# A change to a kernel

A Trainium2 kernel in Tile for eight cores. Each change is traced through the code before it is run; then its result is given, and at the end why.

## The inputs

From the reference program:

~~~python
D_MODEL = 1024
BATCH = 1
SEQ = 1024
DEPTH = 2
GRID_W = 64
CTX_LEN = 256
N_MIXERS = 2
D_FF = 4 * D_MODEL
N_MOD = 6
NORM_EPS = 1e-6
MLA_HEADS = 8
MLA_NOPE = 128
MLA_ROPE = 64
MLA_V = 128
MLA_Q_RANK = 384
MLA_KV_RANK = 256
ROPE_BASE = 10000.0
Q_BLOCK = 128
GLA_HEADS = 4
GLA_DK = D_MODEL // 2 // GLA_HEADS
GLA_DV = D_MODEL // GLA_HEADS
GLA_GATE_RANK = 16
GLA_TAU = 16.0
GLA_CHUNK = 64
kernel_name = 'hybrid_mla_gla_diffusion_trunk'
_drawn_inputs = setup_float32
def setup_float32(seed: int = 0) -> dict:
    key = jax.random.key(0)
    ks = jax.random.split(key, 32)
    D = D_MODEL
    n_a = (DEPTH + N_MIXERS - 1) // N_MIXERS
    n_b = DEPTH // N_MIXERS
    def nrm(k, shape, scale):
        return jax.random.normal(k, shape, jnp.float32) * scale
    return {
        'x': nrm(ks[0], (BATCH, SEQ, D), 1.0),
        'c': nrm(ks[1], (BATCH, D), 1.0),
        'ctx': nrm(ks[2], (BATCH, CTX_LEN, D), 1.0),
        'c_ctx': nrm(ks[3], (D,), 1.0),
        'ada_w': nrm(ks[4], (DEPTH, D, N_MOD * D), 0.5 * D ** -0.5),
        'ada_b': nrm(ks[5], (DEPTH, N_MOD * D), 0.02),
        'norm_g': 1.0 + nrm(ks[6], (DEPTH, 4, D), 0.02),
        'mlp_w1': nrm(ks[7], (DEPTH, D, D_FF), D ** -0.5),
        'mlp_w2': nrm(ks[8], (DEPTH, D_FF, D), D_FF ** -0.5),
        'mla_w_dq': nrm(ks[9], (n_a, D, MLA_Q_RANK), D ** -0.5),
        'mla_g_q': 1.0 + nrm(ks[10], (n_a, MLA_Q_RANK), 0.02),
        'mla_w_uq': nrm(ks[11], (n_a, MLA_Q_RANK, MLA_HEADS * (MLA_NOPE + MLA_ROPE)), MLA_Q_RANK ** -0.5),
        'mla_w_dkv': nrm(ks[12], (n_a, D, MLA_KV_RANK + MLA_ROPE), D ** -0.5),
        'mla_g_kv': 1.0 + nrm(ks[13], (n_a, MLA_KV_RANK), 0.02),
        'mla_w_ukv': nrm(ks[14], (n_a, MLA_KV_RANK, MLA_HEADS * (MLA_NOPE + MLA_V)), MLA_KV_RANK ** -0.5),
        'mla_w_o': nrm(ks[15], (n_a, MLA_HEADS * MLA_V, D), (MLA_HEADS * MLA_V) ** -0.5),
        'gla_w_q': nrm(ks[16], (n_b, D, GLA_HEADS * GLA_DK), D ** -0.5),
        'gla_w_k': nrm(ks[17], (n_b, D, GLA_HEADS * GLA_DK), D ** -0.5),
        'gla_w_v': nrm(ks[18], (n_b, D, GLA_HEADS * GLA_DV), D ** -0.5),
        'gla_w_r': nrm(ks[19], (n_b, D, GLA_HEADS * GLA_DV), D ** -0.5),
        'gla_w_gate1': nrm(ks[20], (n_b, 2, D, GLA_GATE_RANK), D ** -0.5),
        'gla_w_gate2': nrm(ks[21], (n_b, 2, GLA_GATE_RANK, GLA_HEADS * GLA_DK), GLA_GATE_RANK ** -0.5),
        'gla_b_gate': nrm(ks[22], (n_b, 2, GLA_HEADS * GLA_DK), 0.1),
        'gla_g_o': 1.0 + nrm(ks[23], (n_b, GLA_DV), 0.02),
        'gla_w_o': nrm(ks[24], (n_b, GLA_HEADS * GLA_DV, D), (GLA_HEADS * GLA_DV) ** -0.5),
    }
def setup_float32(seed=0):
    import zlib
    import numpy as np
    out = dict(_drawn_inputs(seed))
    spreads = {}
    factors = {'norm_g': 2.887, 'mla_g_q': 8.0, 'mla_g_kv': 6.382, 'gla_b_gate': 3.213, 'gla_g_o': 8.0}
    for name, (base, spread) in spreads.items():
        noise = np.random.default_rng([zlib.crc32(name.encode()), seed]).standard_normal(out[name].shape)
        drawn = base * np.exp(spread * noise) if base else spread * noise
        out[name] = jnp.asarray(drawn.astype(out[name].dtype))
    for name, factor in factors.items():
        out[name] = (out[name] * factor).astype(out[name].dtype)
    return out
def setup_inputs():
    return {k: jnp.asarray(v).astype(jnp.bfloat16) for k, v in setup_float32(0).items()}
~~~

## The kernel

This version passes the check below. Parts that the changes do not touch are left out, as marked.

~~~python
import contextlib
import numpy as np
import ml_dtypes
import concourse.bass as bass
from concourse import mybir
from concourse.libnrt import PhysicalAddress, get_dma_mask_from_physical, logical_to_physical_core_id
A8 = ("core_a", "core_b", "hbm")
bf = mybir.dt.bfloat16
f32 = mybir.dt.float32
u16 = mybir.dt.uint16
f16 = mybir.dt.float16
AF = mybir.ActivationFunctionType
Op = mybir.AluOpType
AX = mybir.AxisListType
GROUPS = [list(range(8))]
EPS = 1e-6
SC = (128 + 64) ** -0.5
def input_shard_spec():
    return {
        "x": (None, A8, None),
        "ctx": (None, A8, None),
        "ada_w": (None, None, A8),
        "ada_b": (None, A8),
        "mlp_w1": (None, None, A8),
        "mlp_w2": (None, A8, None),
        "mla_w_uq": (None, None, A8),
        "mla_w_ukv": (None, None, A8),
    }
def _consts():
    ident = np.eye(128, dtype=np.float32)
    ones = np.ones((128, 128), np.float32)
# ... lines 32 to 52 left out
def kernel(tc, ins, outs):
    nc = tc.nc
    V, A, G, T, SP = nc.vector, nc.scalar, nc.gpsimd, nc.tensor, nc.sync
# ... lines 56 to 60 left out
    SYNC = mybir.DependencyInfo(mybir.DependencyClass.Sync, mybir.DependencyReason.DATA)
    pid = SP.partition_id()
    def load(dst, src, after=None):
        i = SP.dma_start(out=dst, in_=src)
        if after is not None:
            tc.add_manual_dep(i.ins, after.ins.name, SYNC, reason="load order")
        return i
    def xchg(o, i, pat, kind):
        with tc.collective(replica_groups=GROUPS, shared_outs=[o], sems=1) as cc:
            (r,) = cc.sems
            inc = cc.remote_dma_broadcast_einops(o, i, remote_sem=r, **{kind: pat})
            cc.wait_inc(r, inc, acquire=[o])
    def mm(o, pairs):
        n = len(pairs)
        for idx, (l, r) in enumerate(pairs):
            last = T.matmul(o, lhsT=l, rhs=r, start=(idx == 0), stop=(idx == n - 1))
        return last
    with tc.sbuf_pool(name="wts", bufs=1) as W, tc.sbuf_pool(name="act", bufs=1) as P:
        ca = P.tile([128, 640], bf, name="ca")
        mpool = tc.sbuf_pool(name="mla", bufs=1, reuse_waits="tile")
        MP = mpool.__enter__()
        xl = MP.tile([128, 1024], bf, name="xl")
        xc = MP.tile([32, 1024], bf, name="xc")
        vecs = MP.tile([128, 128], bf, name="vecs")
        V.memset(vecs[:], 0.0)
        vc0 = MP.tile([16, 128], bf, name="vc0")
# ... lines 87 to 90 left out
        A.dma_start(out=vc0[8:16, :], in_=ins["c_ctx"][:].rearrange("(k p) -> k p", p=128))
        A.dma_start(out=vecs[16:80, :], in_=ins["norm_g"][:, :, :].rearrange("d n (k p) -> (d n k) p", p=128))
        A.dma_start(out=vecs[80:92, :], in_=ins["ada_b"][:, :].rearrange("d (k p) -> (d k) p", p=128))
        A.dma_start(out=vecs[92:95, :], in_=ins["mla_g_q"][0].rearrange("(k p) -> k p", p=128))
        A.dma_start(out=vecs[95:97, :], in_=ins["mla_g_kv"][0].rearrange("(k p) -> k p", p=128))
        A.dma_start(out=vecs[97:99, :], in_=ins["gla_g_o"][0].rearrange("(k p) -> k p", p=128))
        A.preload_act_table_set("natural_log_exp_and_others")
        ada = [W.tile([128, 8, 1024], bf, name="ada0", tag="w16", bufs=4)]
        def load_ada(t, d, after=None):
            src = ins["ada_w"][d].rearrange("(k p) c -> p k c", p=128)
            for q in range(4):
                load(t[:, 2 * q:2 * q + 2, 0:768], src[:, 2 * q:2 * q + 2, :], after)
        load_ada(ada[0], 0)
        wdkv = W.tile([128, 8, 512], bf, name="wdkv", tag="w8a", bufs=2)
        wdq = W.tile([128, 8, 512], bf, name="wdq", tag="w8a", bufs=2)
        load(wdkv[:, :, 0:320], ins["mla_w_dkv"][0].rearrange("(k p) c -> p k c", p=128))
        csk = P.tile([128, 160], f16, name="csk")
        load(csk[:, 0:128], cs_d[:, bass.ds(pid * 128, 128)])
        load(csk[:, 128:160], cs_d[:, 1024:1056])
        wukv = W.tile([128, 2, 256], bf, name="wukv")
        wuq = W.tile([128, 3, 256], bf, name="wuq")
        idf = P.tile([128, 128], f32, name="idf")
        idh = P.tile([128, 128], f16, name="idh")
        mgb = P.tile([128, 1024], f16, name="mgb")
        ident, ones, dup = ca[:, 0:128], ca[:, 128:256], ca[:, 256:384]
        eps = P.tile([128, 1], f32, name="eps")
        V.memset(eps[:], EPS)
        epsd = P.tile([128, 1], f32, name="epsd")
        V.memset(epsd[:], EPS / 256.0)
        oms = []
        for e_ in (18, 9, 10):
            om = P.tile([128, 128], bf, name=f"om{e_}")
            V.memset(om[:], 2.0 ** -e_)
            oms.append(om)
        one = P.tile([128, 1], f32, name="one")
        V.memset(one[:], 1.0)
        c80 = P.tile([128, 1], f32, name="c80")
        V.memset(c80[:], 80.0)
        def swap_cols(t_, base, kk):
            for b in range(4):
                G.tensor_copy(out=t_[:, 0:kk, base + 64 + 16 * b: base + 80 + 16 * b],
                              in_=t_[:, 0:kk, base + 16 * (b ^ 1): base + 16 * (b ^ 1) + 16])
        swap_cols(wdkv, 256, 8)
        V.tensor_copy(out=idf[:], in_=ident)
        V.tensor_copy(out=idh[:], in_=ident)
        xT = P.tile([128, 8, 160], f32, name="xT")
        vT = P.tile([128, 128], f32, name="vT")
        scT = P.tile([128, 8, 2], bf, name="scT")
        hT = P.tile([128, 8, 160], f16, name="hT")
        sq = P.tile([128, 8, 160], bf, name="sq")
        yq = P.tile([128, 8, 160], bf, name="yq")
        xy = P.tile([128, 8, 160], bf, name="xy")
        xS = P.tile([128, 8, 160], f16, name="xS")
        Sxx = P.tile([128, 160], f32, name="Sxx")
        tmp = P.tile([128, 8, 160], f16, name="tmp", tag="yg", bufs=2)
        mods = [None, None]
        def ada_mm(d, adat, psp):
            ps = psp.tile([128, 512], f32, name="b")
            for k in range(8):
                for j in range(6):
                    T.matmul(ps[:, 2 * j:2 * j + 2], lhsT=adat[:, k, j * 128:(j + 1) * 128], rhs=scT[:, k, :],
                             start=(k == 0 and j == 0), stop=(k == 7), skip_group_check=True)
            return ps
        def ada_loc(d, ps):
            mloc = P.tile([128, 6, 2], f32, name=f"mloc{d}")
            ml_i = V.tensor_tensor(out=mloc[:], in0=ps[:, 0:12].rearrange("p (j v) -> p j v", v=2),
                            in1=vT[:, 80 + 6 * d:86 + 6 * d].unsqueeze(2).to_broadcast([128, 6, 2]), op=Op.add)
            return mloc, ml_i
        def make_mod(d, mloc):
            M = P.tile([128, 8, 12], f32, name=f"M{d}")
# ... lines 161 to 163 left out
            def g(n):
                o = 16 + d * 32 + n * 8
                return vT[:, o:o + 8].unsqueeze(2).to_broadcast([128, 8, 2])
            for nm, sl, n, add in (("s1", 1, 0, 1.0), ("g1", 2, 1, 0.0), ("s2", 4, 2, 1.0), ("g2", 5, 3, 0.0)):
                t_ = P.tile([128, 8, 2], f32, name=f"{nm}_{d}")
# ... lines 169 to 174 left out
        def rstd_from(psp, sqs, n, inv, dt=f32, div=1.0, fill=None, keep=None):
            ps = psp.tile([128, 512], f32, name="b")
# ... lines 177 to 180 left out
            r = MP.tile([128, 160], f32, name="rstd", bufs=2)
# ... lines 182 to 187 left out
            rh = P.tile([128, 160], f16, name="rstdh", bufs=2)
            A.activation(out=rh[:, 0:n], in_=r[:, 0:n], func=AF.Exp, scale=-0.5)
            return rh
        def spread(src, n, mul=1.0):
            t_ = P.tile([128, 8, 160], f16, name="spread", bufs=3)
            G.tensor_scalar(out=t_[:, :, 0:128], in0=src[:, :, 0:1].to_broadcast([128, 8, 128]), scalar1=mul, scalar2=1.0,
                            op0=Op.mult, op1=Op.mult)
            if n > 128:
                G.tensor_scalar(out=t_[:, :, 128:160], in0=src[:, :, 1:2].to_broadcast([128, 8, 32]), scalar1=mul, scalar2=1.0,
                                op0=Op.mult, op1=Op.mult)
            return t_
        def post_part(ys, GB, SB, yg, ygs, n):
            for c0, nch, y in ys:
                c1 = c0 + nch
                A.activation(out=sq[:, c0:c1, 0:n], in_=y, func=AF.Square)
                V.tensor_tensor(out=yg[:, c0:c1, 0:n], in0=y, in1=GB[:, c0:c1, 0:n], op=Op.mult)
                if c1 == 8:
                    V.tensor_tensor(out=yq[:, c0:c1, 0:n], in0=yg[:, c0:c1, 0:n], in1=yg[:, c0:c1, 0:n], op=Op.mult)
                (V if c0 else G).tensor_tensor(out=xy[:, c0:c1, 0:n], in0=yg[:, c0:c1, 0:n], in1=xT[:, c0:c1, 0:n], op=Op.mult)
                if c1 < 8:
                    A.activation(out=yq[:, c0:c1, 0:n], in_=yg[:, c0:c1, 0:n], func=AF.Square)
                G.tensor_tensor(out=ygs[:, c0:c1, 0:n], in0=yg[:, c0:c1, 0:n], in1=SB[:, c0:c1, 0:n], op=Op.mult)
        last_h, last_e = [], []
        def resid(bank, wbank, groups, yg, ygs, BB, n, nw, mid=None):
            def wm(rhs, k):
                o = wbank()
                w = rhs.shape[1] * (rhs.shape[2] if len(rhs.shape) > 2 else 1)
                for _ in range(k):
                    T.matmul(o[:, 0:w], lhsT=ident, rhs=rhs, start=True, stop=True)
# ... lines 217 to 230 left out
            rh = P.tile([128, 160], f16, name="rstdh", bufs=2)
            r2 = P.tile([128, 160], f16, name="rstdh", bufs=2)
            t_ = P.tile([128, 160], f32, name="ssum", bufs=1)[:, 0:n]
# ... lines 234 to 236 left out
            def bc(v, a, b):
                return v[:, 0:n].unsqueeze(1).to_broadcast([128, b - a, n])
            def by_r(a, b):
                return V.tensor_tensor(out=ygs[:, a:b, 0:n], in0=ygs[:, a:b, 0:n], in1=bc(rh, a, b), op=Op.mult)
            def add_x(a, b):
                return V.tensor_tensor(out=ygs[:, a:b, 0:n], in0=ygs[:, a:b, 0:n], in1=xS[:, a:b, 0:n], op=Op.add)
            def by_r2(a):
                return V.tensor_tensor(out=ygs[:, a:a + 2, 0:n], in0=ygs[:, a:a + 2, 0:n], in1=bc(r2, a, a + 2), op=Op.mult)
            def to_h(a):
                i = V.tensor_tensor(out=hT[:, a:a + 2, 0:n], in0=ygs[:, a:a + 2, 0:n], in1=BB[:, a:a + 2, 0:n], op=Op.add)
                if nw or a < 4:
                    wm(hT[:, a:a + 2, 0:n], 3)
                return i
            tp = [t_, pst[2][:, 0:n], pst[1][:, 0:n], Sxx[:, 0:n], rh[:, 0:n]]
            def tt(o, a, b, op):
                return V.tensor_tensor(out=o, in0=a, in1=b, op=op)
            def norm2():
                i = V.tensor_scalar(out=t_, in0=t_, scalar1=EPS, scalar2=None, op0=Op.max)
                A.activation(out=t_, in_=t_, func=AF.Ln)
                last_e.append(A.activation(out=r2[:, 0:n], in_=t_, func=AF.Exp, scale=-0.5))
                wm(r2[:, 0:n], 4)
                return i
# ... lines 259 to 268 left out
            if nw:
                wm(hT[:, 6:8, 0:n], nw)
            def add_xT(k, after=lh, square=True):
                a = 4 * (k % 2)
                b = a + 4
                with tc.issue_after(after.ins):
                    if k < 2:
                        return V.tensor_tensor(out=yg[:, a:b, 0:n], in0=yg[:, a:b, 0:n], in1=bc(rh, a, b), op=Op.mult)
                    i = V.tensor_tensor(out=xT[:, a:b, 0:n], in0=xT[:, a:b, 0:n], in1=yg[:, a:b, 0:n], op=Op.add)
                if square:
                    A.activation(out=sq[:, a:b, 0:n], in_=xT[:, a:b, 0:n], func=AF.Square)
                return i
            return add_xT
        def sum_xx(pb, n):
            mm(pb[:, 0:n], [(ones, sq[:, c, 0:n]) for c in range(8)])
            A.activation(out=Sxx[:, 0:n], in_=pb[:, 0:n], func=AF.Identity, scale=1 / 1024, bias=eps[:, 0:1])
        def warm(psp, rhs, n, name="b", bufs=None):
            ps = psp.tile([128, 512], f32, name=name) if bufs is None else psp.tile([128, 512], f32, name=name, bufs=bufs)
            w = 1
            for d_ in rhs.shape[1:]:
                w *= d_
            for _ in range(n):
                T.matmul(ps[:, 0:w], lhsT=ident, rhs=rhs, start=True, stop=True)
        BANKS = [(0, 3), (3, 3), (6, 2)]
        wo = W.tile([128, 8, 1024], bf, name="wo", tag="w16", bufs=4)
        ada1 = W.tile([128, 8, 1024], bf, name="ada1", tag="w16", bufs=4)
        wm0 = W.tile([128, 8192], bf, name="wm0", tag="w16", bufs=4)
        w1 = wm0[:, 0:4096].rearrange("p (k c) -> p k c", k=8)
        w2 = wm0[:, 4096:8192].rearrange("p (k c) -> p k c", k=4)
        orv = P.tile([128, 8, 160], bf, name="orv")
        if True:
            csq = MP.tile([128, 1280], f16, name="csq")
            qT = MP.tile([128, 1280], f16, name="qT")
            qrT = MP.tile([128, 1280], f16, name="qrT")
            KT = MP.tile([128, 1280], f16, name="KT")
            Vt = MP.tile([128, 10, 128], bf, name="Vt")
            ckr = MP.tile([128, 8, 3, 160], f16, name="ckr")
            cqr = MP.tile([128, 8, 3, 160], f16, name="cqr")
            ckT = MP.tile([128, 3, 160], f16, name="ckT")
            cqT = MP.tile([128, 3, 160], f16, name="cqT")
            with tc.psum_pool(name="psA", bufs=8, reuse_waits="tile") as ps:
                pv = ps.tile([128, 1024], bf, name="b")
                T.transpose(pv[:, 0:16], vc0[:], ident[0:16, 0:16])
                cT = P.tile([128, 16], f32, name="cT")
                V.tensor_copy(out=cT[:], in_=pv[:, 0:16])
                sg = MP.tile([128, 16], f32, name="sg")
# ... lines 315 to 320 left out
                pxl = ps.tile([128, 1024], bf, name="b")
                pxc = ps.tile([128, 1024], bf, name="b")
# ... lines 323 to 330 left out
                pv = ps.tile([128, 1024], bf, name="b")
# ... lines 332 to 356 left out
                pk = ps.tile([128, 512], f32, name="b")
                for m in range(3):
                    mm(pk[:, m * 160:(m + 1) * 160], [(wdkv[:, k, m * 128:(m + 1) * 128], hT[:, k, :]) for k in range(8)])
                sqk = MP.tile([128, 3, 160], bf, name="sqk", bufs=2)
                A.activation(out=sqk[:, 0:2, :], in_=pk[:, 0:320].rearrange("p (m t) -> p m t", m=2), func=AF.Square)
                krs = MP.tile([128, 160], f16, name="krs")
                V.tensor_tensor(out=krs[:], in0=pk[:, 320:480], in1=csk[:], op=Op.mult)
                rk = rstd_from(ps, [sqk[:, 0, :], sqk[:, 1, :]], 160, 1.0 / 256)
                pkr = ps.tile([128, 512], f32, name="b")
# ... lines 366 to 371 left out
                pq = ps.tile([128, 512], f32, name="b")
                for m in range(3):
                    mm(pq[:, m * 160:(m + 1) * 160], [(wdq[:, k, m * 128:(m + 1) * 128], hT[:, k, :]) for k in range(8)])
                sqq = MP.tile([128, 3, 160], bf, name="sqk", bufs=2)
# ... lines 376 to 382 left out
                BLK = [(0, lambda t_, k: t_[:, 0:4, k, 0:128], 512), (512, lambda t_, k: t_[:, 4:8, k, 0:128], 512),
                       (1024, lambda t_, k: t_[:, 0:8, k, 128:160], 256)]
                for o0, f, n in BLK:
                    pb = ps.tile([128, 512], f32, name="b")
                    mm(pb[:, 0:n], [(wukv[:, k, 0:128], f(ckr, k)) for k in range(2)])
                    A.copy(out=KT[:, o0:o0 + n], in_=pb[:, 0:n])
                ckc = MP.tile([128, 2, 256], f16, name="ckc")
# ... lines 390 to 394 left out
                for j0, j1 in ((0, 4), (4, 8), (8, 10)):
                    pb = ps.tile([128, 512], f32, name="b")
# ... lines 397 to 400 left out
                for o0, f, n in BLK:
                    pb = ps.tile([128, 512], f32, name="b")
                    mm(pb[:, 0:n], [(wuq[:, k, 0:128], f(cqr, k)) for k in range(3)])
                    A.mul(out=qT[:, o0:o0 + n], in_=pb[:, 0:n], mul=SC)
                    pb = ps.tile([128, 512], f32, name="b")
# ... lines 406 to 411 left out
            def load_mlp(d, w1t, w2t, after):
                s1 = ins["mlp_w1"][d].rearrange("(k p) c -> p k c", p=128)
                s2 = ins["mlp_w2"][d].rearrange("(k p) c -> p k c", p=128)
                for q in range(2):
                    load(w1t[:, 4 * q:4 * q + 4, :], s1[:, 4 * q:4 * q + 4, :], after)
                for q in range(2):
                    load(w2t[:, 2 * q:2 * q + 2, :], s2[:, 2 * q:2 * q + 2, :], after)
            load_mlp(0, w1, w2, lastV)
            load_ada(ada1, 1, lastV)
            wk = W.tile([128, 8, 512], bf, name="wk", tag="w8a", bufs=2)
            wq = W.tile([128, 8, 512], bf, name="wq", tag="w8a", bufs=2)
            wv = W.tile([128, 8, 1024], bf, name="wv", tag="w16", bufs=4)
            wr = W.tile([128, 8, 1024], bf, name="wr", tag="w16", bufs=4)
            wgo = W.tile([128, 8, 1024], bf, name="wgo", tag="w16", bufs=4)
            wg1 = W.tile([128, 8, 48], bf, name="wg1")
            cg = W.tile([128, 775], f16, name="cg")
            load(cg[:], cg_d[:, :], lastV)
            wg2 = W.tile([64, 2, 512], bf, name="wg2")
            def load_nm(t_, nm, nq, after):
                src = ins[nm][0].rearrange("(k p) c -> p k c", p=128)
                s = 8 // nq
                for q in range(nq):
                    load(t_[:, s * q:s * q + s, :], src[:, s * q:s * q + s, :], after)
# ... lines 435 to 437 left out
            oT = MP.tile([128, 8, 160], bf, name="oT")
            with tc.psum_pool(name="psB", bufs=1, reuse_waits="tile") as ps:
                st_ = {}
                def scores(i):
                    lat = i < 8
                    qs = slice(i * 128, (i + 1) * 128)
                    S = ps.tile([128, 1536], f32, name="S", bufs=2)
# ... lines 445 to 451 left out
                    mx = MP.tile([128, 1], f32, name="mx", bufs=3)
                    V.tensor_reduce(out=mx[:], in_=S[:, 0:nk], axis=AX.X, op=Op.max, negate=True)
                    p = MP.tile([128, 1280], bf, name="p", bufs=3)
                    rs = MP.tile([128, 1], f32, name="rs", bufs=4)
# ... lines 456 to 458 left out
                def transposes(i):
                    p, rs, nj = st_[i]
                    pT = MP.tile([128, 1280], bf, name="pT", bufs=2)
                    for h0 in range(0, nj, 5):
                        h1 = min(nj, h0 + 5)
                        pp = ps.tile([128, 1024], bf, name="pt", bufs=2)
                        for j in range(h0, h1):
                            T.transpose(pp[:, (j - h0) * 128:(j - h0 + 1) * 128], p[:, j * 128:(j + 1) * 128], ident)
                        eng = V.tensor_copy if h0 == 0 else A.copy
                        eng(out=pT[:, h0 * 128:h1 * 128], in_=pp[:, 0:(h1 - h0) * 128])
                    return pT
                def pv_mul(i, pT, po):
                    p, rs, nj = st_[i]
                    ri = MP.tile([128, 1], f32, name="ri", bufs=3)
                    V.reciprocal(out=ri[:], in_=rs[:])
                    mm(po, [(pT[:, j * 128:(j + 1) * 128], Vt[:, (j if nj > 2 else 8 + j), :]) for j in range(nj)])
                    on = MP.tile([128, 128], bf, name="on", bufs=5)
                    A.activation(out=on[:], in_=po, func=AF.Copy, scale=ri[:, 0:1])
                    return on
                def out_t(idx, ons):
                    pot = ps.tile([128, 1024], bf, name="pt", bufs=2)
                    for j, on in enumerate(ons):
                        T.transpose(pot[:, j * 128:(j + 1) * 128], on[:], ident)
                    n = len(ons)
                    pv_ = pot[:, 0:n * 128]
                    if idx[0] >= 8:
                        V.tensor_copy(out=oT[:, :, 128:160], in_=pv_.rearrange("p (r t) -> p r t", r=8))
                    else:
                        V.tensor_copy(out=oT[:, idx[0]:idx[0] + n, 0:128], in_=pv_.rearrange("p (i t) -> p i t", i=n))
# ... lines 488 to 506 left out
        def mlp_f(BP, d, n, w1t):
            hgt = BP.tile([128, 10240], f16, name="hg", tag="big", bufs=2)
            hg = hgt[:, 0:64 * n].rearrange("p (q r c t) -> p q r c t", q=4, r=8, c=2)
            fT = BP.tile([128, 4, 8, 160], bf, name="fT")
            with tc.collective(replica_groups=GROUPS, shared_outs=[hg[:, q] for q in range(4)], sems=4) as cc:
                incs = [cc.remote_dma_broadcast_einops(hg[:, q], hT[:, 2 * q:2 * q + 2, 0:n], remote_sem=cc.sems[q],
                                                       repeat="R p c t -> S p R c t") for q in range(4)]
                with tc.psum_pool(name=f"psM{d}", bufs=8, reuse_waits="tile") as ps:
                    pf = [[ps.tile([128, 512], f32, name="b") for m in range(4)] for b in range(2)]
# ... lines 516 to 523 left out
                    def act2(o, p, i):
                        w = p.shape[1]
                        rl = BP.tile([128, 512], bf, name="rl", bufs=4)
                        if i % 4 < 3:
                            A.activation(out=rl[:, 0:w], in_=p, func=AF.Relu)
                        else:
                            V.tensor_scalar(out=rl[:, 0:w], in0=p, scalar1=0.0, scalar2=None, op0=Op.max)
                        rv = rl[:, 0:w].rearrange("p (r t) -> p r t", r=o.shape[1])
                        V.tensor_tensor(out=o, in0=rv, in1=rv, op=Op.mult)
# ... lines 533 to 535 left out
                    if n > 128:
                        for m in range(4):
                            pc = ps.tile([128, 512], f32, name="b")
# ... lines 539 to 542 left out
        def mlp_y0(BP, fT, w2t, post, tail):
            yp = BP.tile([128, 10240], bf, name="yp", tag="big", bufs=2)
            yr = BP.tile([128, 10240], bf, name="yr", tag="big", bufs=2)
            def view(t_, c0, nch):
                return t_[:, c0 * 1280:(c0 + nch) * 1280].rearrange("p (s c t) -> p s c t", s=8, c=nch)
            with tc.collective(replica_groups=GROUPS, shared_outs=[view(yr, *g) for g in BANKS], sems=3) as cc, \
                    tc.psum_pool(name="psY0", bufs=8, reuse_waits="tile") as ps:
                incs = []
                for gi, (c0, nch) in enumerate(BANKS):
                    yv = view(yp, c0, nch)
                    for c in range(nch):
                        for r0, nr, t0, t1 in ((0, 4, 0, 128), (4, 4, 0, 128), (0, 8, 128, 160)):
                            py = ps.tile([128, 512], f32, name="b")
# ... lines 556 to 563 left out
                with tc.issue_after(lasty.ins):
                    sum_xx(ps.tile([128, 512], f32, name="b"), 160)
                for gi, (c0, nch) in enumerate(BANKS):
                    yv = view(yr, c0, nch)
                    cc.wait_inc(cc.sems[gi], incs[gi], acquire=[yv])
                    pb = ps.tile([128, 512], f32, name="b")
                    mm(pb[:, 0:nch * 160], [(ident, yv[:, r, :, :]) for r in range(8)])
                    post(ps, c0, nch, pb[:, 0:nch * 160].rearrange("p (c t) -> p c t", t=160))
                return tail(lambda: ps.tile([128, 512], f32, name="b"))
        YB = [(0, 512), (512, 256), (768, 256)]
        def mlp_y1(BP, fT, w2t, post):
            yp = BP.tile([128, 10240], bf, name="yp", tag="big", bufs=2)
            yr = BP.tile([128, 10240], bf, name="yr", tag="big", bufs=2)
            def view(t_, c0, n):
                return t_[:, c0 * 8:(c0 + n) * 8].rearrange("p (s c) -> p s c", s=8)
            with tc.collective(replica_groups=GROUPS, shared_outs=[view(yr, *g) for g in YB], sems=3) as cc, \
                    tc.psum_pool(name="psY1", bufs=8, reuse_waits="tile") as ps:
                incs = []
                for gi, (c0, n) in enumerate(YB):
                    yv = view(yp, c0, n)
                    step = 512 // n
                    for s in range(0, 8, step):
                        py = ps.tile([128, 512], f32, name="b")
# ... lines 587 to 593 left out
                    if gi == 1:
                        yv = view(yr, *YB[0])
                        cc.wait_inc(cc.sems[0], incs[0], acquire=[yv])
                        yh = BP.tile([128, 4, 512], bf, name="yh")
                        pre = G.tensor_tensor(out=yh[:], in0=yv[:, 0:4, :], in1=yv[:, 4:8, :], op=Op.add)
                for gi, (c0, n) in enumerate(YB):
# ... lines 600 to 605 left out
                    pb = ps.tile([128, 512], f32, name="b")
                    mm(pb[:, 0:n], [(ident, yv[:, r, :]) for r in range(nr)])
                    post(ps, gi, c0, n, pb[:, 0:n])
        with tc.psum_pool(name="psC", bufs=8, reuse_waits="tile") as ps:
            yg = P.tile([128, 8, 160], f16, name="yg", tag="yg", bufs=2)
            ygs = P.tile([128, 8, 160], f16, name="ygs", tag="yg", bufs=2)
            for c0, nch in BANKS:
                pb = ps.tile([128, 512], f32, name="b")
# ... lines 614 to 618 left out
            b_ = lambda: ps.tile([128, 512], f32, name="b")
# ... lines 620 to 625 left out
        BP = bpool.__enter__()
# ... lines 627 to 632 left out
        dgs = BP.tile([128, 8, 128], f16, name="dgs")
# ... lines 634 to 643 left out
        yg = P.tile([128, 8, 160], f16, name="yg", tag="yg", bufs=2)
        ygs = P.tile([128, 8, 160], f16, name="ygs", tag="yg", bufs=2)
        def to_gla(b_):
            pbs = [b_(), b_()]
            def gain_rows():
                for hh in range(2):
                    mm(pbs[hh][:], [(ones, dgs[:, 4 * hh:4 * hh + 4, :])])
            f = resid(b_, b_, BANKS, yg, ygs, BB1, 160, 0, gain_rows)
            with tc.issue_after(last_e[-1].ins):
                for hh in range(2):
                    A.copy(out=mgb[:, hh * 512:(hh + 1) * 512], in_=pbs[hh][:])
            return f
        add_xT = mlp_y0(BP, fT, w2, lambda ps, c0, nch, pb: post_part([(c0, nch, pb)], GB2, SB1, yg, ygs, 160),
                        to_gla)
        wm1 = W.tile([128, 8192], bf, name="wm1", tag="w16", bufs=4)
# ... lines 659 to 663 left out
        with tc.sbuf_pool(name="gla", bufs=1, reuse_waits="tile") as Q:
            hg33 = Q.tile([64, 160], bf, name="hg33")
            V.memset(hg33[:], 1.0)
            aT = Q.tile([128, 8, 128], bf, name="aT")
            G.memset(aT[:], 0.0)
            ktok = Q.tile([128, 640], bf, name="ktok")
            vl = Q.tile([128, 1024], bf, name="vl")
            vc = Q.tile([128, 256], bf, name="vc")
            qd = Q.tile([128, 512], bf, name="qd")
            kd = Q.tile([128, 512], bf, name="kd")
            Es = Q.tile([128, 2, 16], f32, name="Es")
            qt = Q.tile([128, 8, 128], bf, name="qt")
            kt = Q.tile([128, 8, 128], bf, name="kt")
            Us = [Q.tile([128, 8, 130 + 2 * l], f32, name=f"Us{l}") for l in range(2)]
            Ur = [Q.tile([128, 8, 130 + 2 * l], f32, name=f"Ur{l}") for l in range(2)]
            ss = Q.tile([128, 8, 256], bf, name="ss")
            sr = Q.tile([128, 8, 256], bf, name="sr")
            rc = Q.tile([128, 1024], f32, name="rc")
            xtm = W.tile([128, 8, 512], bf, name="xtm", tag="w8a", bufs=2)[:].rearrange("p k c -> p (k c)")
            xtm, ygr, rtok = xtm[:, 0:2048].bitcast(f32), xtm[:, 2048:3072].bitcast(f16), xtm[:, 3072:3074].bitcast(f32)
            rsil = Q.tile([128, 1024], bf, name="rsil")
            with tc.psum_pool(name="psE", bufs=1, reuse_waits="tile") as ps:
                def bank():
                    return ps.tile([128, 512], f32, name="b", bufs=4)
                def wide():
                    return ps.tile([128, 1024], f32, name="z", bufs=2)
                hl, hc = (lambda k: hT[:, k, 0:128]), (lambda k: hT[:, k, 128:160])
                ph = bank()
                lph = mm(ph[0:48, 0:160], [(wg1[:, k, :], hT[:, k, :]) for k in range(8)])
# ... lines 693 to 701 left out
                for d in range(2):
# ... lines 703 to 707 left out
                    za = Q.tile([128, 640], f32, name="za", bufs=2)
# ... lines 709 to 713 left out
                for z, za in zs:
                    zm = Q.tile([128, 640], f16, name="zm", bufs=2)
                    with tc.issue_after(lxa.ins):
                        lxa = V.tensor_scalar(out=zm[:], in0=z[:, 0:640], scalar1=80.0, scalar2=0.0, op0=Op.add, op1=Op.min)
                    A.activation(out=za[:], in_=za[:], func=AF.Ln, bias=one[:, 0:1])
                    with tc.issue_after(lxa.ins):
                        lxa = V.tensor_tensor(out=zm[:], in0=zm[:], in1=za[:], op=Op.subtract)
                    g.append(zm)
                with tc.issue_after(zlast.ins):
                    pb = bank()
                    lk = mm(pb[:], [(hl(k), wk[:, k, :]) for k in range(8)])
                    A.copy(out=ktok[:, 0:512], in_=pb[:])
                def v_lat(hh):
                    pb = bank()
                    i = mm(pb[:], [(hl(k), wv[:, k, hh * 512:(hh + 1) * 512]) for k in range(8)])
                    V.tensor_copy(out=vl[:, hh * 512:(hh + 1) * 512], in_=pb[:])
                    return i
                with tc.issue_after(lk.ins):
                    lk = v_lat(0)
                psc = bank()
                ke = []
                for d in range(2):
                  with tc.issue_after(lk.ins):
                    z = wide()
                    mm(z[:, 0:512], [(cg[:, 256 * d:256 * d + 128], g[d][:, 0:512])])
                    lk = mm(z[:, 512:640], [(cg[:, 256 * d + 128:256 * d + 256], g[d][:, 512:640])])
                    E = Q.tile([128, 640], bf, name="E", bufs=2)
                    A.activation(out=E[:], in_=z[:, 0:640], func=AF.Exp, scale=1 / 16)
                    k_ = Q.tile([128, 640], bf, name=f"ke{d}")
                    lke = V.tensor_tensor(out=k_[:], in0=ktok[:], in1=E[:], op=Op.mult)
                    ke.append(k_)
                with tc.issue_after(lk.ins):
                    pb = bank()
                    for h in range(4):
                        lvc = mm(pb[32 * h:32 * h + 32, 0:256], [(hc(k), wv[:, k, h * 256:(h + 1) * 256]) for k in range(8)])
                    A.copy(out=vc[:], in_=pb[:, 0:256])
                for d in range(2):
                    for h in range(4):
                        mm(psc[:, 16 * d + 3 * h:16 * d + 3 * h + 3], [(g[d][:, h * 128:(h + 1) * 128], cg[:, 768:771])])
                    lastd = mm(psc[:, 16 * d + 12:16 * d + 16], [(g[d][:, 512:640], cg[:, 771:775])])
                A.activation(out=Es[:].rearrange("p d e -> p (d e)"), in_=psc[:, 0:32], func=AF.Exp, scale=1 / 16)
                EsL = Es[:, :, 0:12].rearrange("p d (h e) -> p h d e", e=3)
                EsC = Es[:, :, 12:16].rearrange("p d h -> p h d")
# ... lines 757 to 761 left out
                for l in range(2):
                    UV = Us[l][:, :, 0:128].bitcast(bf).rearrange("p (h v) (d c) -> p h d v c", v=2, d=2)
                    for h in range(4):
                        pb = bank()
                        for d in range(2):
                            if l == 0:
                                lu = mm(pb[:, 256 * d:256 * d + 256], [(ke[d][32 * h:32 * h + 32, 512:640], vc[32 * h:32 * h + 32, :])])
                            else:
                                mm(pb[:, 256 * d:256 * d + 256], [(ke[d][:, h * 128:(h + 1) * 128], vl[:, h * 256:(h + 1) * 256])])
                        o_, i_ = UV[:, h], pb[:].rearrange("p (d v c) -> p d v c", d=2, v=2)
                        if l or h % 2:
                            A.copy(out=o_, in_=i_)
                        else:
                            luv = V.tensor_copy(out=o_, in_=i_)
                    if l == 0:
                        with tc.issue_after(lu.ins):
                            v_lat(1)
                add_xT(3, add_xT(2, luv, False), False)
                with tc.collective(replica_groups=GROUPS, shared_outs=[Ur[0][:], Ur[1][:]], sems=2) as cc:
                    incs = [cc.remote_dma_broadcast_einops(Ur[l][:], Us[l][:], remote_sem=cc.sems[l], rearrange="R p S f -> S p R f")
                            for l in range(2)]
                    with tc.issue_after(cc.triggers[-1].ins):
                        G.tensor_tensor(out=xS[:, :, 0:128], in0=xT[:, :, 0:128], in1=SB3[:, :, 0:128], op=Op.mult)
                    Eb = {}
                    for d in range(2):
                        pb = bank()
                        for h in range(4):
                            mm(pb[:, h * 128:(h + 1) * 128], [(g[d][:, h * 128:(h + 1) * 128], cg[:, 512 + 128 * d:640 + 128 * d])])
                        for sg_ in (1.0, -1.0):
                            e_ = Q.tile([128, 512], bf, name="Eb", bufs=4)
                            A.activation(out=e_[:], in_=pb[:], func=AF.Exp, scale=sg_ / 16)
                            Eb[d, sg_] = e_
                    pr = wide()
                    def r_mm(hh):
                        for e in range(4 * hh, 4 * hh + 4):
                            mm(pr[:, e * 128:(e + 1) * 128], [(wr[:, k, e * 128:(e + 1) * 128], hl(k)) for k in range(8)])
                    def sig(hh):
                        x_ = rc[:, hh * 512:(hh + 1) * 512]
                        A.activation(out=x_, in_=pr[:, hh * 512:(hh + 1) * 512], func=AF.Relu, bias=c80[:, 0:1])
                        A.activation(out=x_, in_=x_, func=AF.Exp, scale=-1.0, bias=c80[:, 0:1])
                        A.activation(out=x_, in_=x_, func=AF.Ln, bias=one[:, 0:1])
                        A.activation(out=x_, in_=x_, func=AF.Exp, scale=-1.0)
# ... lines 804 to 812 left out
                    for l in range(2):
                        cc.wait_inc(cc.sems[l], incs[l], acquire=[Ur[l][:]])
                        UV = Ur[l][:, :, 0:128].bitcast(bf).rearrange("p r (d c) -> p r d c", d=2)
                        for i in range(8):
                            for d in range(2):
                                r = i if d == 0 else 7 - i
                                if l == 1:
                                    sd, sc_ = ss[:, r, d * 128:(d + 1) * 128], Ur[1][:, r, 130 + d:131 + d]
                                    if d == 0:
                                        with tc.issue_after(lss.ins):
                                            lss = A.activation(out=sd, in_=st[d], func=AF.Copy, scale=sc_)
                                    else:
# ... lines 825 to 831 left out
                                sn = Q.tile([128, 128], f32, name=f"st{d}", bufs=8)
                                lst = V.scalar_tensor_tensor(out=sn[:], in0=st[d], scalar=Ur[l][:, r, 128 + d:129 + d],
                                                       in1=UV[:, r, d, :], op0=Op.mult, op1=Op.add)
                                st[d] = sn[:]
                with tc.issue_after(lsg.ins):
                    G.tensor_tensor(out=sq[:, :, 0:128], in0=xT[:, :, 0:128], in1=xT[:, :, 0:128], op=Op.mult)
                with tc.issue_after(lss.ins):
                    A.copy(out=kd[:], in_=pkd[:])
                    sig(1)
                with tc.issue_after(lst.ins):
                    for t_, src, s_ in ((qt, qd, 1.0), (kt, kd, -1.0)):
                        for d in range(2):
                            V.tensor_tensor(out=t_[:, 4 * d:4 * d + 4, :].rearrange("p h t -> p (h t)"), in0=src[:],
                                            in1=Eb[d, s_ if d == 0 else -s_][:], op=Op.mult)
                    for d in range(2):
                        pa = bank()
                        for h in range(4):
                            mm(pa[:, h * 128:(h + 1) * 128], [(kt[:, 4 * d + h, :], qt[:, 4 * d + h, :])])
                        V.copy_predicated(out=aT[:, 4 * d:4 * d + 4, :],
                                          mask=ca[:, 384 + 128 * d:512 + 128 * d].bitcast(u16).unsqueeze(1).to_broadcast([128, 4, 128]),
                                          data=pa[:].rearrange("p (h t) -> p h t", h=4))
                    prv = pr[:].rearrange("p (h v t) -> p v h t", v=2, t=128)
                    for v in range(2):
                        for hh in range(2):
                            V.scalar_tensor_tensor(out=rsil[:].rearrange("p (h v t) -> p v h t", v=2, t=128)[:, v, 2 * hh:2 * hh + 2], in0=prv[:, v, 2 * hh:2 * hh + 2], scalar=vT[:, 97 + v:98 + v],
                                                   in1=rc[:].rearrange("p (h v t) -> p v h t", v=2, t=128)[:, v, 2 * hh:2 * hh + 2], op0=Op.mult, op1=Op.mult)
                po = wide()
                def out_mm(e, l, r, first=False):
                    T.matmul(po[:, e * 128:(e + 1) * 128], lhsT=l, rhs=r, start=first, stop=False, skip_group_check=True)
                for e in range(8):
                    h, vh = e // 2, e % 2
                    lv = vl[:, h * 256 + vh * 128:h * 256 + (vh + 1) * 128]
                    out_mm(e, lv, aT[:, h, :], e % 4 == 0)
                    out_mm(e, lv, aT[:, 4 + h, :])
                late = [bank() for _ in range(3)]
                mm(late[0][:, 0:128], [(ones, sq[:, c, 0:128]) for c in range(8)])
                for hh in range(2):
                    for m in range(4):
                        T.transpose(late[1 + hh][:, m * 128:(m + 1) * 128], xT[:, hh * 4 + m, 0:128], idf[:])
                xchg(sr[:], ss[:], "R p S f -> S p R f", "rearrange")
                sqo = Q.tile([128, 8, 128], bf, name="sqo")
                yv = Q.tile([128, 1024], bf, name="yv")
                ygl = Q.tile([128, 8, 128], bf, name="ygl")
                pn = bank()
                rn = Q.tile([128, 512], f32, name="rn")
                rnh = Q.tile([128, 512], bf, name="rnh")
                for e in range(8):
                    out_mm(e, sr[:, e, 0:128], qt[:, e // 2, :])
                    out_mm(e, sr[:, e, 128:256], qt[:, 4 + e // 2, :])
                for hh in range(2):
                    sl, s2_ = slice(hh * 512, hh * 512 + 512), slice(hh * 256, hh * 256 + 256)
                    A.activation(out=sqo[:, hh * 4:hh * 4 + 4, :].rearrange("p e t -> p (e t)"), in_=po[:, sl], func=AF.Square)
                    V.tensor_tensor(out=yv[:, sl], in0=po[:, sl], in1=rsil[:, sl], op=Op.mult)
                    for h in range(2 * hh, 2 * hh + 2):
                        mm(pn[:, h * 128:(h + 1) * 128], [(ones, sqo[:, 2 * h, :]), (ones, sqo[:, 2 * h + 1, :])])
                wz = wide()
                for k_ in range(4):
                    T.matmul(wz[:, 0:512], lhsT=ident, rhs=sqo[:, 4:8, :], start=True, stop=True)
                for hh in range(2):
# ... lines 891 to 893 left out
                    V.tensor_tensor(out=ygl[:, hh * 4:hh * 4 + 4, :].rearrange("p (h v) t -> p h v t", v=2),
                                    in0=yv[:, hh * 512:hh * 512 + 512].rearrange("p (h v t) -> p h v t", v=2, t=128),
                                    in1=rnh[:, s2_].rearrange("p (h t) -> p h t", h=2).unsqueeze(2).to_broadcast([128, 2, 2, 128]),
                                    op=Op.mult)
                with tc.issue_after(lrn.ins):
                    A.activation(out=Sxx[:, 0:128], in_=late[0][:, 0:128], func=AF.Identity, scale=1 / 1024, bias=eps[:, 0:1])
                    for hh in range(2):
                        A.copy(out=xtm[:, hh * 512:(hh + 1) * 512], in_=late[1 + hh][:])
                yg = P.tile([128, 8, 160], f16, name="yg", tag="yg", bufs=2)
                ygs = P.tile([128, 8, 160], f16, name="ygs", tag="yg", bufs=2)
                for hh in range(2):
                    pb = bank()
                    for m in range(4):
                        c = hh * 4 + m
# ... lines 908 to 910 left out
                def yg_rows():
                    pt_ = ps.tile([128, 1024], f16, name="b", bufs=4)
                    for c in range(8):
                        T.transpose(pt_[:, c * 128:(c + 1) * 128], yg[:, c, 0:128], idh[:])
                    ptok = bank()
                    mm(ptok[:, 0:1], [(sq[:, c, 0:128], oms[0][:, 0:1]) for c in range(8)])
                    rows.extend((pt_, ptok))
# ... lines 918 to 927 left out
        BP = bpool.__enter__()
        of = BP.tile([128, 1024], bf, name="of")
        ygt = BP.tile([128, 1024], f32, name="ygt")
        fT, _ = mlp_f(BP, 1, 128, w1b)
        s2 = BP.tile([128, 4], f32, name="s2")
        def fin(ps, gi, c0, n, pb):
            sc = BP.tile([128, 512], bf, name="sc", bufs=2)
            A.activation(out=sc[:, 0:n], in_=pb, func=AF.Square, accum_out=s2[:, gi:gi + 1])
            V.tensor_tensor(out=ygt[:, c0:c0 + n], in0=pb, in1=mgb[:, c0:c0 + n], op=Op.mult)
            if gi == 1:
                V.tensor_tensor(out=s2[:, 3:4], in0=s2[:, 0:1], in1=s2[:, 1:2], op=Op.add)
                V.tensor_scalar(out=s2[:, 3:4], in0=s2[:, 3:4], scalar1=1 / 1024, scalar2=EPS, op0=Op.mult, op1=Op.add)
        mlp_y1(BP, fT, w2b, fin)
        rt = BP.tile([128, 1], f32, name="rt")
        A.activation(out=rt[:], in_=s2[:, 2:3], func=AF.Ln, scale=1 / 1024, bias=s2[:, 3:4])
        A.activation(out=rt[:], in_=rt[:], func=AF.Exp, scale=-0.5)
        ogt = BP.tile([128, 10240], bf, name="og", tag="big", bufs=2)
        og = ogt[:, 0:8192].rearrange("p (q a c) -> p q a c", q=4, a=8)
        outr = out[0].rearrange("(r p) (q f) -> p q r f", p=128, q=4)
        PC = [(0, 128, 0), (0, 128, 1), (0, 128, 2), (0, 64, 3), (64, 128, 3)]
# ... lines 948 to 970 left out
~~~

## The check

Each version is built for the chip and then run in the instruction-level simulator with its race detector on. The run must end, and the outputs must be finite and agree with the reference within bounds. A version can fail by a data race, a semaphore race, a deadlock, NaN or inf, wrong values, a read of memory that it has not written, or a refusal by the build. The simulator fills memory that was never written with NaN and refuses most reads of bytes that still belong to an earlier tile. Tile gives a tile its slot at its first write; tiles of one tag take their slots in the order in which the code first writes them, while other ready work may be reordered; a deadlock over slots is found when the kernel is built.

## Change 1, to the kernel above

~~~diff
--- before.py
+++ after.py
@@ -670,7 +670,6 @@
             vl = Q.tile([128, 1024], bf, name="vl")
             vc = Q.tile([128, 256], bf, name="vc")
             qd = Q.tile([128, 512], bf, name="qd")
-            kd = Q.tile([128, 512], bf, name="kd")
             Es = Q.tile([128, 2, 16], f32, name="Es")
             qt = Q.tile([128, 8, 128], bf, name="qt")
             kt = Q.tile([128, 8, 128], bf, name="kt")
@@ -729,28 +728,28 @@
                     V.tensor_copy(out=vl[:, hh * 512:(hh + 1) * 512], in_=pb[:])
                     return i
                 with tc.issue_after(lk.ins):
-                    lk = v_lat(0)
-                psc = bank()
+                    pb = bank()
+                    for h in range(4):
+                        lk = mm(pb[32 * h:32 * h + 32, 0:256], [(hc(k), wv[:, k, h * 256:(h + 1) * 256]) for k in range(8)])
+                    A.copy(out=vc[:], in_=pb[:, 0:256])
+                psc, pv0 = bank(), bank()
                 ke = []
                 for d in range(2):
-                  with tc.issue_after(lk.ins):
-                    z = wide()
-                    mm(z[:, 0:512], [(cg[:, 256 * d:256 * d + 128], g[d][:, 0:512])])
-                    lk = mm(z[:, 512:640], [(cg[:, 256 * d + 128:256 * d + 256], g[d][:, 512:640])])
+                    with tc.issue_after(lk.ins):
+                        z = wide()
+                        mm(z[:, 0:512], [(cg[:, 256 * d:256 * d + 128], g[d][:, 0:512])])
+                        mm(z[:, 512:640], [(cg[:, 256 * d + 128:256 * d + 256], g[d][:, 512:640])])
+                        for h in range(4):
+                            mm(psc[:, 16 * d + 3 * h:16 * d + 3 * h + 3], [(g[d][:, h * 128:(h + 1) * 128], cg[:, 768:771])])
+                        lk = mm(psc[:, 16 * d + 12:16 * d + 16], [(g[d][:, 512:640], cg[:, 771:775])])
                     E = Q.tile([128, 640], bf, name="E", bufs=2)
                     A.activation(out=E[:], in_=z[:, 0:640], func=AF.Exp, scale=1 / 16)
                     k_ = Q.tile([128, 640], bf, name=f"ke{d}")
                     lke = V.tensor_tensor(out=k_[:], in0=ktok[:], in1=E[:], op=Op.mult)
                     ke.append(k_)
-                with tc.issue_after(lk.ins):
-                    pb = bank()
-                    for h in range(4):
-                        lvc = mm(pb[32 * h:32 * h + 32, 0:256], [(hc(k), wv[:, k, h * 256:(h + 1) * 256]) for k in range(8)])
-                    A.copy(out=vc[:], in_=pb[:, 0:256])
-                for d in range(2):
-                    for h in range(4):
-                        mm(psc[:, 16 * d + 3 * h:16 * d + 3 * h + 3], [(g[d][:, h * 128:(h + 1) * 128], cg[:, 768:771])])
-                    lastd = mm(psc[:, 16 * d + 12:16 * d + 16], [(g[d][:, 512:640], cg[:, 771:775])])
+                    with tc.issue_after(lk.ins):
+                        for k in range(4 * d, 4 * d + 4):
+                            lk = T.matmul(pv0[:], lhsT=hl(k), rhs=wv[:, k, 0:512], start=(k == 0), stop=(k == 7))
                 A.activation(out=Es[:].rearrange("p d e -> p (d e)"), in_=psc[:, 0:32], func=AF.Exp, scale=1 / 16)
                 EsL = Es[:, :, 0:12].rearrange("p d (h e) -> p h d e", e=3)
                 EsC = Es[:, :, 12:16].rearrange("p d h -> p h d")
@@ -776,6 +775,8 @@
                     if l == 0:
                         with tc.issue_after(lu.ins):
                             v_lat(1)
+                with tc.issue_after(luv.ins):
+                    luv = V.tensor_copy(out=vl[:, 0:512], in_=pv0[:])
                 add_xT(3, add_xT(2, luv, False), False)
                 with tc.collective(replica_groups=GROUPS, shared_outs=[Ur[0][:], Ur[1][:]], sems=2) as cc:
                     incs = [cc.remote_dma_broadcast_einops(Ur[l][:], Us[l][:], remote_sem=cc.sems[l], rearrange="R p S f -> S p R f")
@@ -836,10 +837,9 @@
                 with tc.issue_after(lsg.ins):
                     G.tensor_tensor(out=sq[:, :, 0:128], in0=xT[:, :, 0:128], in1=xT[:, :, 0:128], op=Op.mult)
                 with tc.issue_after(lss.ins):
-                    A.copy(out=kd[:], in_=pkd[:])
                     sig(1)
                 with tc.issue_after(lst.ins):
-                    for t_, src, s_ in ((qt, qd, 1.0), (kt, kd, -1.0)):
+                    for t_, src, s_ in ((qt, qd, 1.0), (kt, pkd, -1.0)):
                         for d in range(2):
                             V.tensor_tensor(out=t_[:, 4 * d:4 * d + 4, :].rearrange("p h t -> p (h t)"), in0=src[:],
                                             in1=Eb[d, s_ if d == 0 else -s_][:], op=Op.mult)
@@ -858,16 +858,6 @@
                 po = wide()
                 def out_mm(e, l, r, first=False):
                     T.matmul(po[:, e * 128:(e + 1) * 128], lhsT=l, rhs=r, start=first, stop=False, skip_group_check=True)
-                for e in range(8):
-                    h, vh = e // 2, e % 2
-                    lv = vl[:, h * 256 + vh * 128:h * 256 + (vh + 1) * 128]
-                    out_mm(e, lv, aT[:, h, :], e % 4 == 0)
-                    out_mm(e, lv, aT[:, 4 + h, :])
-                late = [bank() for _ in range(3)]
-                mm(late[0][:, 0:128], [(ones, sq[:, c, 0:128]) for c in range(8)])
-                for hh in range(2):
-                    for m in range(4):
-                        T.transpose(late[1 + hh][:, m * 128:(m + 1) * 128], xT[:, hh * 4 + m, 0:128], idf[:])
                 xchg(sr[:], ss[:], "R p S f -> S p R f", "rearrange")
                 sqo = Q.tile([128, 8, 128], bf, name="sqo")
                 yv = Q.tile([128, 1024], bf, name="yv")
@@ -876,17 +866,24 @@
                 rn = Q.tile([128, 512], f32, name="rn")
                 rnh = Q.tile([128, 512], bf, name="rnh")
                 for e in range(8):
-                    out_mm(e, sr[:, e, 0:128], qt[:, e // 2, :])
+                    out_mm(e, sr[:, e, 0:128], qt[:, e // 2, :], e % 4 == 0)
                     out_mm(e, sr[:, e, 128:256], qt[:, 4 + e // 2, :])
+                for e in range(8):
+                    h, vh = e // 2, e % 2
+                    lv = vl[:, h * 256 + vh * 128:h * 256 + (vh + 1) * 128]
+                    out_mm(e, lv, aT[:, h, :])
+                    out_mm(e, lv, aT[:, 4 + h, :])
                 for hh in range(2):
                     sl, s2_ = slice(hh * 512, hh * 512 + 512), slice(hh * 256, hh * 256 + 256)
                     A.activation(out=sqo[:, hh * 4:hh * 4 + 4, :].rearrange("p e t -> p (e t)"), in_=po[:, sl], func=AF.Square)
                     V.tensor_tensor(out=yv[:, sl], in0=po[:, sl], in1=rsil[:, sl], op=Op.mult)
                     for h in range(2 * hh, 2 * hh + 2):
                         mm(pn[:, h * 128:(h + 1) * 128], [(ones, sqo[:, 2 * h, :]), (ones, sqo[:, 2 * h + 1, :])])
-                wz = wide()
-                for k_ in range(4):
-                    T.matmul(wz[:, 0:512], lhsT=ident, rhs=sqo[:, 4:8, :], start=True, stop=True)
+                late = [bank() for _ in range(3)]
+                mm(late[0][:, 0:128], [(ones, sq[:, c, 0:128]) for c in range(8)])
+                for hh in range(2):
+                    for m in range(4):
+                        T.transpose(late[1 + hh][:, m * 128:(m + 1) * 128], xT[:, hh * 4 + m, 0:128], idf[:])
                 for hh in range(2):
                     s2_ = slice(hh * 256, hh * 256 + 256)
                     A.activation(out=rn[:, s2_], in_=pn[:, s2_], func=AF.Ln, scale=1 / 256, bias=eps[:, 0:1])
~~~

### Trace

1. The diff, in order.
 - Hunk 1 drops the SBUF tile `kd` (bf16, [128, 512], pool `Q`).
 - Hunk 2 removes `v_lat(0)` ahead of the `E` loop. It moves the `vc` matmuls and copy there, allocates `psc, pv0 = bank(), bank()` (tag "b", 4 slots), moves the `psc` matmuls into the d loop, and spreads the eight k steps of `pv0` over d = 0 and 1.
 - Hunk 3 adds `V.tensor_copy(out=vl[:, 0:512], in_=pv0[:])` before `add_xT(3, ...)`.
 - Hunk 4 drops the copy `pkd` → `kd`, and `kt` reads `pkd` directly.
 - Hunk 5 drops the `aT` products and `late` from before `xchg`.
 - Hunk 6 puts the `sr` products first in `po` with the start flag, then the `aT` products, moves `late` after `pn`, and drops `wz`.

2. `kd` is named in three printed places: its allocation, the copy, and the `kt` tuple. All three go. The lines between 804 and 812 that make `pkd` are left out, but the old copy into `kd[:]` ([128, 512]) fixes its shape. `V.tensor_tensor(... in0=src[:], in1=Eb[...])` then has one PSUM input and one SBUF input. The Trainium skill's page on PSUM allows VectorE at most one tensor input from PSUM, so the operand is legal. The output `kt` is bf16 in SBUF, which is also fine.

3. `vc` now comes first in hunk 2. For h = 0..3 the matmuls write `pb[32*h:32*h+32, 0:256]`, separate quadrants of one bank, each a group of eight with its own start. The start clears only the quadrants written, so the four groups do not disturb each other. `lk` is rebound to the last of them and is a real instruction. The removed name `lvc` has no printed reader. `lastd` is also gone; no printed line reads it, and lines 757 to 761 are left out.

4. Does the long group in `pv0` lose its bits? At d = 0, k runs 0..3 with start only at k = 0; at d = 1, k runs 4..7 with stop at k = 7. The `psc` matmuls between them carry start=True, but they write the other tile, and two live PSUM tiles do not share a bank. The sum of eight survives. Within `psc` every product is a single matmul, so a cleared bit costs nothing: d = 0 writes columns 0..15 and d = 1 writes 16..31, all before `Es` reads `psc[:, 0:32]`.

5. Slots of tag "b": first writes run `vc`'s `pb`, `psc`, `pv0`, then the `pb` tiles of the U loop. `pv0` stays live until the hunk 3 copy, leaving three slots for the others. Taking the slots in rotation from `psc` = 0 and `pv0` = 1, the l = 0 banks are h0 = 2, h1 = 3, h2 = 0, h3 = 1. Then h3 would need the release of `pv0`. That release is the copy behind `luv`, and `luv` is the h = 2 copy of l = 0, which does not depend on h3. From slots alone no cycle appears there, provided the copy has no other predecessor; step 6 looks at what else it touches.

6. Who writes `vl[:, 0:512]` before its first read? The old code ran `lk = v_lat(0)` early, writing columns 0..511. That call is removed. The remaining calls:
 - `v_lat(1)`, under `if l == 0`, writes `vl[:, 512:1024]`.
 - The new copy writes `vl[:, 0:512]`.

 By hand: l = 0 reads only `vc`; h = 3 finishes, then `v_lat(1)`. At l = 1, h = 0 reads columns 0..255, h = 1 reads 256..511, h = 2 reads 512..767, h = 3 reads 768..1023.

 The new `with tc.issue_after(luv.ins):` stands at the indentation of `for l in range(2):` and of `add_xT(3, ...)`, so the copy is traced once, after both trips of l. Its text position is after the four heads of l = 1.

7. Could the scheduler move the copy ahead of these reads? `issue_after(luv.ins)` only places it behind the h = 2 VectorE copy of l = 0, and on the queue that would allow an early place. But dependencies are recorded as the code is traced: the h = 0 and h = 1 matmuls are traced as readers of `vl[:, 0:512]`, and the copy is a later writer of the same bytes. It is therefore held behind them as a write after a read. So the reads come first on every schedule. This also corrects step 5: the copy, and with it the release of `pv0`, waits for l = 1's h = 0 and h = 1 matmuls. If slots went strictly in rotation, h3 of l = 0 would wait on that release, but those h = 0, 1 products need only other slots; whether a cycle closes depends on slot choice. With slots taken from whichever is free, three remain and circulate, so no deadlock is established.

8. What is in those bytes? `vl` is a `Q.tile` with a single allocation; its slot is given at its first write, now `v_lat(1)`, which fills only columns 512..1023. Columns 0..511 hold nothing of this tile: either never-written bytes or remnants of an earlier tile in the "gla" pool's space. Lines 757 to 761 are left out but the diff leaves them untouched, and in the old code `v_lat(0)` was the printed producer of this half.

9. The rest, briefly. `po` covers two banks; e = 0 and e = 4 start them with the `sr` products, e = 1..3 find cleared bits and overwrite, and the `aT` products then add. `pn` and three `late` tiles occupy four "b" slots, as many as before; `pn` is read by the `rn` activation, which frees the next one. `wz` had no printed reader.

10. Weighing: the start flags, PSUM reads and `late` order hold. The certain fault is the l = 1 matmuls at h = 0 and 1 reading `vl[:, 0:512]` before its only writer. This would be met at the read itself, ahead of any NaN carried to an output. A slot cycle is a possibility only under rotation. The forecast is a failure by reading bytes the tile has not written.

Verdict before the run: it reads memory that it has not written, or goes out of bounds (chance of passing: 4 in 100).

### Result

The version read memory that it had not written, or went out of bounds.

~~~text
concourse.bass_interp.WorkerFailure: Worker process crashed during simulation: 1 (exit code 1), 2 (exit code 1), 3 (exit code 1), 4 (exit code 1), 5 (exit code 1), 6 (exit code 1), 7 (exit code 1), 8 (exit code 1)
Worker 1 raised RuntimeError: Attempt to read data for sbuf tensor vl_1699 (id: 180) accessed memory that's potentially conflicting with
- yp_1383 (line 544, id: 168)
(The other workers' errors are in this exception's `raised`, and on stderr.)
~~~

## Trying a fix

Step 6 found it: `vl_1699` is `vl`, whose columns 0 to 511 the `l == 1` products read before the `pv0` copy, so those bytes still belong to `yp_1383`, the tile the message places at line 544. The copy must be traced before trip `l == 1`.

~~~diff
--- before.py
+++ after.py
@@ -774,8 +774,8 @@
                             luv = V.tensor_copy(out=o_, in_=i_)
                     if l == 0:
+                        with tc.issue_after(luv.ins):
+                            luv = V.tensor_copy(out=vl[:, 0:512], in_=pv0[:])
                         with tc.issue_after(lu.ins):
                             v_lat(1)
-                with tc.issue_after(luv.ins):
-                    luv = V.tensor_copy(out=vl[:, 0:512], in_=pv0[:])
                 add_xT(3, add_xT(2, luv, False), False)
                 with tc.collective(replica_groups=GROUPS, shared_outs=[Ur[0][:], Ur[1][:]], sems=2) as cc:
~~~

The copy now precedes every reader of `vl[:, 0:512]`, so heads 0 and 1 of `l == 1` wait for it, and it waits for the old tile's last use. It needs only `pv0` and the head 2 copy of `l == 0`, so releasing the slot closes no cycle among the four "b" slots. What remains is a fault hidden behind the first, in the longer life of `pkd`, the reordered `po` group or left-out lines. Chance of passing: 88 in 100.

The patched version passed the check.

The run confirms the new place of the copy for the whole version; it was not run on a chip, and it tests neither the longer life of `pkd` nor the reordered `po` group alone. The patch cures the fault: both trips of `d` keep the change's split of `pv0`, and `add_xT` still follows the copy through `luv`. It gives up no printed part of the change, and no other printed place needs mending.

## Why change 1 failed

The check's statement gives the rule: most reads of bytes that still belong to an earlier tile are refused. Before the change, `lk = v_lat(0)` was traced ahead of the U loop and filled this half of `vl` before any head read it. The code settles that a chip would be harmed too: the l = 1 sums for heads 0 and 1 would multiply leftover bytes (not run on a chip).

The trace in hindsight. The forecast of a failure was right. Steps 6 to 8 decided it, and the message settles step 8's choice between "never-written bytes or remnants of an earlier tile" in favour of remnants.

Step 5's proviso, that the copy has no other predecessor, does not hold; step 7 says so and corrects it. Step 7's remark that the l = 1 products of h = 0 and h = 1 "need only other slots" overlooks that tiles of one tag are first written in code order: under strict rotation their banks would stand behind that of h3, and the cycle would close. The slot cycle that step 7 left open rested on a guess about slot choice. In the failing version the result settles only that the build finished, so no such deadlock was found. The patched version does not have it, its copy coming before the l = 1 reads.

Step 9's `rn` reader is left out of the listing but printed in the diff's last hunk. Steps 2, 3 and 8 touch left-out lines; the finding does not rest on those lines.

To carry over. When the write that fills a slice moves to a later place, list every reader of the slice, loop trip by loop trip, and check that the write is traced before the first of them; `issue_after` on an earlier instruction does not move it ahead of readers already traced.
